# A change to a kernel

A Trainium2 kernel in raw Bass. Each change is traced through the code before it is run; then its result is given, and at the end why.

## The inputs

From the reference program:

~~~python
D_MODEL = 1024
BATCH = 1
SEQ = 512
DEPTH = 1
NSA_HEADS = 16
NSA_KV_GROUPS = 2
NSA_HEADS_PER_GROUP = NSA_HEADS // NSA_KV_GROUPS
NSA_HEAD_DIM = 64
CMP_BLOCK = 32
CMP_STRIDE = 16
CMP_HIDDEN = 256
SLC_BLOCK = 64
SLC_TOPN = 16
WINDOW = 512
Q_BLOCK = 128
ROPE_THETA = 500000.0
ROPE_DIM = NSA_HEAD_DIM // 4
FORCED_SCORE = 1.0e4
RET_HEADS = 8
RET_KEY_DIM = 64
RET_VAL_DIM = 128
RET_CHUNK = 128
RET_ROPE_THETA = 10000.0
D_FF = 2816
EPS = 1e-6
GN_EPS = 1e-5
NEG_INF = -1e30
NSA_Q_W = NSA_HEADS * NSA_HEAD_DIM
NSA_KV_W = NSA_KV_GROUPS * NSA_HEAD_DIM
NSA_GATE_W = 3 * NSA_HEADS
RET_QK_W = RET_HEADS * RET_KEY_DIM
RET_V_W = RET_HEADS * RET_VAL_DIM
IN_WIDTHS = (NSA_Q_W, NSA_KV_W, NSA_KV_W, NSA_KV_W, NSA_KV_W, NSA_KV_W, NSA_KV_W,
             NSA_GATE_W, RET_QK_W, RET_QK_W, RET_V_W, RET_V_W, 2 * D_MODEL)
D_IN = sum(IN_WIDTHS)
CHUNK = 64
D_MIX = D_MODEL
DIFF_HEADS = 4
DIFF_QK_DIM = 64
DIFF_V_DIM = 2 * DIFF_QK_DIM
DIFF_WIDTH = DIFF_HEADS * DIFF_V_DIM
def setup_inputs(seed=0):
    out = dict(first_inputs(seed))
    for name, value in second_inputs(seed + 1).items():
        if name != "x":
            out[name + "_2"] = value
    return out
def setup_inputs(seed=0):
    import zlib
    import numpy as np
    out = dict(_drawn_inputs(seed))
    spreads = {}
    factors = {'ffn1_norm': 5.458,
     'mix_norm': 4.074,
     'cmp_pos_emb': 3.727,
     'ret_gn_gain': 8.0,
     'ffn2_norm': 7.522,
     'final_norm': 2.933,
     'rel_bias_2': 3.162,
     'ada_b_2': 4.879,
     'norm_g_2': 3.673,
     'diff_q_norm_2': 8.0,
     'diff_k_norm_2': 8.0,
     'diff_lambda_2': 5.944,
     'diff_sub_norm_2': 4.576,
     'mla_q_a_norm_2': 8.0,
     'mla_kv_a_norm_2': 8.0,
     'w_uq_2': 3.551,
     'w_uk_2': 3.914,
     'mla_q_norm_2': 8.0,
     'mla_k_norm_2': 8.0}
    for name, (base, spread) in spreads.items():
        noise = np.random.default_rng([zlib.crc32(name.encode()), seed]).standard_normal(out[name].shape)
        drawn = base * np.exp(spread * noise) if base else spread * noise
        out[name] = __import__('jax').numpy.asarray(drawn.astype(out[name].dtype))
    for name, factor in factors.items():
        out[name] = (out[name] * factor).astype(out[name].dtype)
    return out
~~~

## The kernel

This version passes the check below. Parts that the changes do not touch are left out, as marked.

~~~python
from contextlib import ExitStack
import math
import numpy as np
import concourse.bass as bass
from concourse import mybir
F32 = mybir.dt.float32
F32R = mybir.dt.float32r
BF16 = mybir.dt.bfloat16
I32 = mybir.dt.int32
ALU = mybir.AluOpType
ACT = mybir.ActivationFunctionType
AX = mybir.AxisListType.X
P = 128
S = 512
# ... lines 15 to 23 left out
HEADS = 16
GROUPS = 2
DH = 64
NCMP = (S - 32) // 16 + 1
NCP = 32
NROW = 2 * NCP
T2W = 2 * 512 + 16
RH = 8
SCALE = DH ** -0.5
# ... lines 33 to 58 left out
def constants():
# ... lines 60 to 97 left out
    decay = np.where(d[None] >= 0, np.exp(np.maximum(d, 0)[None] * lg[:, None, None]), 0.0) * SCALE
    return c, decay.astype(np.float32)
def build(nc, A, out):
    ctx = ExitStack()
    with ctx:
        ctx.enter_context(nc.allow_non_contiguous_dma(reason="short vectors of one number a feature"))
        names = {}
        def sem(name):
            if name not in names:
                names[name] = ctx.enter_context(nc.semaphore(name))
            return names[name]
        base = [16512]
        def at(name, shape, dt, offset=None):
            size = int(np.prod(shape[1:])) * 4
            if offset is None:
# ... lines 113 to 158 left out
        mask = at("mask", [P, S], F32, N0 + 32 * KB)
# ... lines 160 to 172 left out
        kcr = at("kcr", [P, GROUPS, NCP], F32, N0 + 45 * KB + 512)
        vcz = at("vcz", [P, 4, GROUPS, DH], F32, ARENA + 78 * KB)
        pTc = at("pTc", [P, NT, 4, P], F32, N0 + 16 * KB)
        sc = [at(f"sc{i}", [P, HEADS, NCP], F32, N0 + (34 + 2 * i) * KB) for i in range(2)]
# ... lines 177 to 245 left out
        bank = [ctx.enter_context(nc.psum_tensor(f"bank{i}", [P, S], F32)) for i in range(8)]
# ... lines 247 to 322 left out
        acc_after = []
        for i, name in enumerate(names_in_order):
            s1 = first_slab[names_in_order[i + 1]] if i + 1 < len(names_in_order) else len(slabs)
            a1 = first_acc[names_in_order[i + 1]] if i + 1 < len(names_in_order) else n_acc[0]
            ns = s1 - first_slab[name]
            acc_after += [first_acc[name] + (a1 - first_acc[name]) // ns * (j + 1) for j in range(ns)]
        landed, per_slot = [], [0, 0]
        for s, (parts, kt, w) in enumerate(slabs):
            per_slot[s % 2] += 16 * len(parts)
            landed.append(per_slot[s % 2])
        def slab_view(buf, s):
            _, kt, w = slabs[s]
            return buf[:, 0:kt * w].rearrange("p (k w) -> p k w", k=kt)
        s_raw = [sem(f"w_landed{i}") for i in range(2)]
        s_hi, s_lo, s_used = sem("w_hi_ready"), sem("w_lo_ready"), sem("w_used")
        acc_full, acc_free = sem("acc_full"), sem("acc_free")
        block = ctx.enter_context(nc.Block())
        Z_ORDER = [4, 5, 6, 7, 0, 1, 2, 3]
        N_ROWS = 2 + 2 * NT
        row_bank = lambda b: bank[6 + b % 2]
        rows_of = lambda v: v.rearrange("(k p) -> k p", p=P)
        row_of = lambda v: v.rearrange("(k p) -> k p", k=1)
        VECS = [(g, rows_of(v)) for g, v in (
            (G_F1, A["ffn1_norm"][0]), (G_MIX, A["mix_norm"][0]), (G_F2, A["ffn2_norm"][0]), (G_FIN, A["final_norm"]),
            (G_N2, A["norm_g_2"][0]), (G_C, A["c_2"][0]), (G_ADAB, A["ada_b_2"][0]), (G_QA, A["mla_q_a_norm_2"][0]),
            (G_KVA, A["mla_kv_a_norm_2"][0]), (G_SUB, A["diff_sub_norm_2"][0]),
            (G_QN, A["mla_q_norm_2"][0, 0:128]), (G_KN, A["mla_k_norm_2"][0, 0:128]))]
        VECS += [(G_GN, A["ret_gn_gain"][0]), (G_LAM + 4, rows_of(A["mla_q_a_norm_2"][0]))]
        HALF_VECS = [(G_DQ, row_of(A["diff_q_norm_2"][0])), (G_DK, row_of(A["diff_k_norm_2"][0])),
                     (G_QP, row_of(A["mla_q_norm_2"][0, 128:192])), (G_KP, row_of(A["mla_k_norm_2"][0, 128:192])),
                     (G_LAM, A["diff_lambda_2"][0])]
        N_VEC_DMAS = len(VECS) - 1 + 2 * len(HALF_VECS)
# ... lines 355 to 364 stand in the diff
        score_bank = lambda u: bank[2 * (u % 2):2 * (u % 2) + 2] if u < U0 else bank[2 - 2 * (u % 2):4 - 2 * (u % 2)]
        FIRST = [min(u for u in range(U0) if UNITS[u][0] == hp) for hp in range(8)]
        FULL_AT = {COMPRESSED: 0}
        for hp in range(1, 8):
            FULL_AT[max(u for u in range(U0) if UNITS[u][0] == hp)] = hp
        attended = lambda u: u + 1 - sum(1 for w in UNITS[:u + 1] if w[0] is None)
        @block.sync
        def _(sp):
            def load(dst, src, name):
                sp.dma_start(dst, src).then_inc(sem(name), 16)
            def load_x(half):
                q = slice(half * D // 2, (half + 1) * D // 2)
                for t in range(NT):
                    load(xin[:, t, q], A["x"][0, t * P:(t + 1) * P, q], f"xin_landed{half}")
            load(cst[:, 0:2 * P], A["consts"][:, 0:2 * P], "ident_landed")
            load_x(0)
            for s, (parts, kt, w) in enumerate(slabs):
                if s == 1:
                    load_x(1)
                if s == 2:
                    for g, v in VECS[1:]:
                        load(vrow[g:g + v.shape[0], :], v, "vec_landed")
                    for g, v in HALF_VECS:
                        for r0 in (0, 64):
                            load(vrow[g:g + v.shape[0], r0:r0 + 64], v, "vec_landed")
                    load(cst[:, 2 * P:], A["consts"][:, 2 * P:], "const_landed")
                if s >= 2:
                    sp.wait_ge(s_hi, s - 1)
                    sp.wait_ge(s_lo, s - 1)
                v = slab_view(w_raw[s % 2], s)
                for k0, k1, c0, c1, src in parts:
                    dst = v[:, k0:k1, c0:c1]
# ... lines 397 to 418 left out
                if s == first_slab["zg"] + 1:
                    for i in range(2):
                        sp.wait_ge(sem(f"bias_stored{i}"), 128)
                    for h in range(4):
                        for t in range(NT):
                            if h:
                                sp.wait_ge(sem("nm_ready"), 80 + 4 * h - 3 + t)
                            else:
                                sp.wait_ge(sem("s_full"), U0 + 8)
# ... lines 428 to 447 left out
        def _(pool):
            def weigh(u):
                hp, t, br = UNITS[u]
# ... lines 451 to 454 left out
            for u in range(U0):
                if UNITS[u][0] is not None:
# ... lines 457 to 463 left out
        def tick(ins, name):
            ins.then_inc(sem(name), 1)
            count[name] = count.get(name, 0) + 1
            return count[name]
# ... lines 468 to 478 left out
        def _(act):
# ... lines 480 to 490 left out
            def each_slab(name, tile_work, per_slab, first=0):
# ... lines 492 to 494 left out
                for s in range(n):
                    if s >= first:
# ... lines 497 to 546 left out
            def norm_square(src):
# ... lines 548 to 550 left out
                tick(act.activation(nsq[q % 4][:, :], src, ACT.Square), "ssq")
            def norm_sqrt(sums, batch, parts, scale):
                act.wait_ge(sem("smm"), sums)
# ... lines 554 to 556 left out
                tick(ins, "sstd")
# ... lines 558 to 577 left out
            def ffn(f, n):
                def gate(i, a):
                    if f == "ffn2" and a < first_acc["ffn2_down0"]:
                        prepare(i)
                    if i % 2 == 0:
                        m = count.get("act_gate", 0)
                        act.wait_ge(acc_free, a + 1)
                        tick(act.activation(silu[m % 2][:, :], silu[m % 2][:, :], ACT.Silu), "act_gate")
# ... lines 586 to 592 left out
                                act.wait_ge(sem("win_ready"), 2)
                                act.wait_ge(sem("hid_ready"), 2 * KF)
                            if 2 <= i < 6:
                                signs(4 * i - 7)
                                signs(4 * i - 5)
                        continue
                    each_slab(f"{f}_down{half}", tile_done(n) if half else nothing, 1)
            def signs(i):
                if i >= EARLY + STEPS:
                    act.wait_ge(sem("bmm"), i - STEPS + 1)
                b = STEP_ORDER[i % 8] + i // 8 * 8
                act.activation(step_of(i)[:, :], posb, ACT.Sign, bias=tsig[:, b:b + 1]).then_inc(sem("sign_ready"), 1)
            def prepare(i):
                if i == 7:
                    act.wait_ge(sem("lam_sum"), 1)
                    act.activation(lamt[:, 2:4], bank[7][:, 0:2], ACT.Exp).then_inc(sem("lam_exp"), 1)
                if i == 15:
                    act.wait_ge(sem("ang_ready"), 1)
                    act.activation(sinM, ang[0][:, :], ACT.Sin)
                    act.activation(cosM, ang[1][:, :], ACT.Sin).then_inc(sem("trig_ready"), 1)
                if i == 17:
                    act.wait_ge(sem("root_in"), 1)
                    act.activation(col[:, G_ROOT:G_ROOT + KD], col[:, G_ROOT:G_ROOT + KD], ACT.Sqrt).then_inc(sem("root_ready"), 1)
            ffn("ffn1", 1)
            big_norm(1)
            each_slab("qk", nothing, 2, 1)
            def vg(i, a):
                act.wait_ge(sem("rst_ready"), 1)
                act.wait_ge(acc_full, a + 1)
                act.activation(gates[:, i, :], bank[a % 4][:, 256:304], ACT.Sigmoid, scale=col[:, G_RST + i:G_RST + i + 1]).then_inc(sem("gates_ready"), 1)
            each_slab("vg", vg, 2)
            def exps(u, b, n, maps, scale):
# ... lines 625 to 630 stand in the diff
                                          accum_out=mstat[:, u % 2, 4 + i:5 + i])
                last.then_inc(sem("p_exp"), 1)
            def evac(u, n, maps):
                act.wait_ge(sem("pt_full"), u + 1)
                if u >= 2:
                    act.wait_ge(sem("pv_done"), attended(u - 2))
                for i in range(maps):
                    last = act.activation(PTm[u % 2][:, i, 0:n], bank[4 + i][:, 0:n], ACT.Copy)
                last.then_inc(sem("pt_evac"), 1)
            def exps1(u):
                hp, t, br = UNITS[u]
                if hp is not None:
                    exps(u, 0, (t + 1) * P, 2, -1.0)
                    return
                seen = sc[t % 2][:, :, 0:8 * t + 8]
                act.wait_ge(sem("cmp_in"), t + 1)
                act.activation(seen, seen, ACT.Exp, scale=SCALE).then_inc(sem("p_exp"), 1)
            def evac1(u):
                hp, t, br = UNITS[u]
                if hp is not None:
                    evac(u, (t + 1) * P, 2)
                    return
                act.wait_ge(sem("pt_full"), u + 1)
                act.activation(pTc[:, t, :, :].rearrange("p j q -> p (j q)"), bank[4][:, :], ACT.Copy).then_inc(sem("pt_evac"), 1)
            exps1(0)
# ... lines 656 to 665 stand in the diff
                for h in (2 * p, 2 * p + 1):
                    act.activation(rv[:, :, h * P:(h + 1) * P], bank[6 + h % 2][:, :].rearrange("p (t n) -> p t n", t=NT), ACT.Square)
                for h in (2 * p, 2 * p + 1):
                    act.activation(ro[:, h, :], bank[6 + h % 2][:, :], ACT.Copy).then_inc(sem("r_o"), 1)
            def value_rows(i, a):
                s, t = i // 4, i % 4
                act.wait_ge(acc_full, a + 1)
                act.wait_ge(acc_free, a)
                if s:
                    act.wait_ge(sem("rv_ready"), i - 3)
                for e in range(2):
                    ins = act.activation(rv[:, t, s * 256 + e * P:s * 256 + e * P + P], bank[a % 4][:, e * P:e * P + P], ACT.Copy,
                                         scale=col[:, G_RST + t:G_RST + t + 1], accum_out=rsum[:, t, e:e + 1])
                ins.then_inc(acc_free, 1)
                if s >= 2 and t == 0:
                    pair_moments(s - 2)
            each_slab("rv", value_rows, 4)
            def rg(i, a):
                if i < 2:
                    pair_moments(2 + i)
                if i:
                    act.wait_ge(acc_free, a)
                    act.activation(rsil[(i - 1) % 4][:, :], rsil[(i - 1) % 4][:, :], ACT.Silu).then_inc(sem("rg_ready"), 1)
                if i == 1:
                    act.wait_ge(sem("r_sums"), 1)
                    act.activation(rstd[:, :], bank[4][:, :], ACT.Sqrt, bias=col[:, G_GNEPS:G_GNEPS + 1], scale=1.0 / P).then_inc(sem("r_std"), 1)
            each_slab("rg", rg, 2)
            rg(RH, first_acc["merge"])
            def merge(i, a):
                if i % 2 == 0:
                    j = i // 2
                    act.wait_ge(acc_free, a + 1)
# ... lines 698 to 704 left out
            def bias_out(t):
# ... lines 706 to 708 left out
                act.activation(bout[t % 2][:, :], bank[6 + t % 2][:, :], ACT.Copy, scale=1.0 / SCALE).then_inc(sem("bias_out"), 1)
# ... lines 710 to 760 left out
                    act.wait_ge(sem("rope_done"), 22)
# ... lines 762 to 775 left out
            def diff_values(i, a):
# ... lines 777 to 779 left out
                if i == 7:
                    exps(U0, 0, S, 1, -1.0)
# ... lines 782 to 800 left out
            def weigh_second_map(v):
                u = U0 + v
# ... lines 803 to 805 left out
            for v in range(len(UNITS2)):
                if UNITS2[v][0] == 0:
                    weigh_second_map(v)
                if v + 1 < len(UNITS2):
                    exps(U0 + 1 + v, 0, S, 2 - UNITS2[v + 1][0], -1.0)
                evac(U0 + v, S, 1)
# ... lines 812 to 832 left out
        def _(pe):
# ... lines 834 to 847 left out
            def mm3(o, l, r, first, last):
                pe.matmul(o, l[0], r[0], start=first, stop=False)
                pe.matmul(o, l[0], r[1], start=False, stop=False)
                return pe.matmul(o, l[1], r[0], start=False, stop=last)
# ... lines 852 to 893 left out
            def norm_sum(weights, quarter, start, stop, again=False):
# ... lines 895 to 898 left out
                if not again:
                    tick(ins, "smm")
            def widen(batch, quarter, row, n=1):
# ... lines 902 to 905 left out
                elif j >= 3:
# ... lines 907 to 912 left out
                tick(ins, "wide_full")
            def rotate(src, which, n=S):
                j = count.get("rope_mm", 0)
                if j >= 2:
                    pe.wait_ge(sem("rope_done"), j - 1 if j < 19 else j)
                tick(pe.matmul(rope_bank(j)[:, 0:n], cst[:, which:which + P], src, start=True, stop=True), "rope_mm")
# ... lines 919 to 992 left out
            for i in range(6):
# ... lines 994 to 998 left out
                for j in range(2):
                    feature_tile(wh, wl, 0, KD, slice(j * P, (j + 1) * P), (h_hi, h_lo))
                    m = 2 * i + j - 1
                    if m == 1:
                        pe.wait_ge(sem("rs_ready"), 2)
                        for t in range(NT):
                            ins = pe.matmul(bank[6][:, t:t + 1], rsx[0:1, t * P:(t + 1) * P], ones[0:1, 0:1], start=True, stop=True)
                        ins.then_inc(sem("rst_full"), 1)
                        pe.wait_ge(acc_free, first_acc["qk"] + 1)
                        rotate(qT[:, 0, :], C_ROTN)
                    if m < 8:
                        pe.wait_ge(acc_free, first_acc["qk"] + m + 1)
                        rotate(qT[:, m, :], C_ROTN)
                    elif m == 10:
                        pe.wait_ge(acc_free, first_acc["qk"] + m + 1)
                        rotate(kv_s[:, 0, :], C_ROTN)
            a0 = acc_at[0]
            for half in range(2):
                wh, wl = use_slab()
                for t in range(NT):
                    if half == 0:
                        pe.wait_ge(acc_free, a0 + t - 3)
                    tokens = slice(t * P, (t + 1) * P)
                    for k in range(4):
                        ins = mm3(bank[(a0 + t) % 4][:, 0:304], (h_hi[:, 4 * half + k, tokens], h_lo[:, 4 * half + k, tokens]),
                                  (wh[:, k, :], wl[:, k, :]), half == 0 and k == 0, half == 1 and k == 3)
                    if half:
                        close_acc(ins)
                    if (half, t) == (0, 2):
                        pe.wait_ge(acc_free, first_acc["qk"] + 12)
                        rotate(kv_s[:, 1, :], C_ROTN)
                    if (half, t) == (1, 1):
                        pe.wait_ge(sem("cmp_landed"), 16 * 9)
                        pe.wait_ge(sem("rst_ready"), 1)
# ... lines 1033 to 1045 stand in the diff
                    ins = pe.transpose(bank[7][:, 256 + c * P:256 + c * P + P], hid[:, c * P:(c + 1) * P], ident)
                ins.then_inc(sem("hidT_full"), 1)
            def compressed():
                pe.wait_ge(sem("hidT_ready"), 5)
                for c in range(2):
                    pe.matmul(bank[7][:, 0:64], w2[:, 0, c, :], hidT[:, c, 0, :, :], start=c == 0, stop=c == 1)
                for g in range(GROUPS):
                    for c in range(2):
                        ins = pe.matmul(bank[7][:, 128 + 64 * g:192 + 64 * g], hrep[:, c, g, :, :],
                                        w2[:, 1, c, 0:64], start=c == 0, stop=c == 1)
                ins.then_inc(sem("cmp_kv"), 1)
            def scores(u):
                hp, t, br = UNITS[u]
                if u >= 2:
                    pe.wait_ge(sem("p_exp"), u - 1)
                if hp is None:
                    pe.wait_ge(sem("rope_done"), 11)
                    for m in range(8):
                        ins = pe.matmul(bank[2 * (u % 2)][:, 2 * m * NCP:2 * (m + 1) * NCP], qT[:, m, t * P:(t + 1) * P],
                                        kcz[:, :, m // 4, :], start=True, stop=True)
                    ins.then_inc(sem("s_full"), 1)
                    return
                n, g = (t + 1) * P, hp // 4
                for e in range(2):
                    r = slice(64 * e, 64 * e + 64)
                    ins = pe.matmul(bank[2 * (u % 2) + e][:, 0:n], qT[r, hp, t * P:(t + 1) * P], kz[r, br, g, 0:n],
                                    start=True, stop=True)
                ins.then_inc(sem("s_full"), 1)
            def turn(u, blocks, maps):
                pe.wait_ge(sem("p_ready"), attended(u))
                if u:
                    pe.wait_ge(sem("pt_evac"), u)
# ... lines 1078 to 1080 left out
                    for b in range(blocks):
                        ins = pe.transpose(bank[4 + i][:, b * P:(b + 1) * P], Pm[u % 2][:, i, b * P:(b + 1) * P], ident)
                ins.then_inc(sem("pt_full"), 1)
            def turn1(u):
                hp, t, br = UNITS[u]
                if hp is not None:
                    turn(u, t + 1, 2)
                    return
                pe.wait_ge(sem("cmp_p"), t + 1)
                pe.wait_ge(sem("pt_evac"), u)
                for j in range(4):
                    ins = pe.transpose(bank[4][:, j * P:(j + 1) * P], sc[t % 2][:, 4 * j:4 * j + 4, :], ident)
                ins.then_inc(sem("pt_full"), 1)
            def values(u):
                hp, t, br = UNITS[u]
                place = lambda e, t: bank[6 + hp % 2][64 * e:64 * e + 64, t * P:(t + 1) * P]
                if hp is not None:
                    pe.wait_ge(sem("pt_evac"), u + 1)
                    if u >= 2 and (t, br) == (0, 0):
                        pe.wait_ge(sem("o_free"), hp - 1)
                    c = 128 * br + 64 * (hp // 4)
                    for b in range(t + 1):
                        for e in range(2):
                            ins = pe.matmul(place(e, t), vtok[:, b, c:c + 64], PTm[u % 2][:, e, b * P:(b + 1) * P],
                                            start=u in FIRST and b == 0, stop=False)
                    ins.then_inc(sem("pv_done"), 1)
                if u in FULL_AT:
                    hp = FULL_AT[u]
                    if hp == 0:
                        pe.wait_ge(sem("pt_evac"), u + 1)
                    for t in range(NT):
                        for e in range(2):
# ... lines 1113 to 1132 stand in the diff
            for i in range(4):
                wh, wl = use_slab()
                for j in range(2):
                    feature_tile(wh, wl, 0, KD, slice(j * P, (j + 1) * P), (h_hi, h_lo))
                    m = 2 * i + j - 1
                    if m >= 0:
                        pe.wait_ge(acc_free, first_acc["rqk"] + m + 1)
                        rotate((rq, rk)[m // 4][:, m % 4, :], C_ROTR)
            def r_scores(i):
                p, kb = i // 4, i % 4
                if i == 0:
                    pe.wait_ge(sem("rope_done"), 19)
                else:
                    pe.wait_ge(sem("r_m"), 2 * i)
                for e in range(2):
                    q = slice(64 * e, 64 * e + 64)
                    ins = pe.matmul(bank[4 + e][:, 0:S - kb * P], rk[q, p, kb * P:(kb + 1) * P], rq[q, p, kb * P:S], start=True, stop=True)
                ins.then_inc(sem("r_s"), 1)
            def r_values(i):
                p, kb = i // 4, i % 4
                pe.wait_ge(sem("r_m"), 2 * i + 2)
                pe.wait_ge(sem("rv_ready"), i + 1)
                if kb == 0 and p:
                    pe.wait_ge(sem("r_o"), 2 * p)
                for e in range(2):
                    h = 2 * p + e
                    ins = pe.matmul(bank[6 + e][:, kb * P:S], rv[:, kb, h * P:(h + 1) * P], rS[2 * (i % 2) + e][:, 0:S - kb * P],
                                    start=kb == 0, stop=kb == 3)
                ins.then_inc(sem("r_pv"), 1)
            def r_step(i):
                if i < 16:
                    r_scores(i)
# ... lines 1165 to 1220 left out
            def bias_four():
# ... lines 1222 to 1224 left out
                for _ in range(4):
# ... lines 1226 to 1231 left out
                    second = g // 4
                    if g % 4 == 3:
                        for part in range(3):
                            for q in range(4):
                                b = i - 3 + q
                                ins = pe.matmul(bank[6 + t % 2][32 * q:32 * q + 32, :], step_w[3 * (b % 2) + part][:, 16 - 16 * second:48 - 16 * second],
                                                step_of(b)[:, :], start=second + part == 0, stop=second == 1 and part == 2)
# ... lines 1239 to 1255 left out
                        pe.wait_ge(sem("rope_done"), 20)
# ... lines 1257 to 1279 left out
                    pe.wait_ge(sem("rope_done"), 22)
# ... lines 1281 to 1329 left out
            def scores2(v):
                kind, h, t = UNITS2[v]
                u, q = U0 + v, slice(UNITS2[v][2] * P, UNITS2[v][2] * P + P)
# ... lines 1333 to 1337 left out
                elif t == 0:
# ... lines 1339 to 1351 left out
            def values2(v):
                kind, h, t = UNITS2[v]
                u, i = U0 + v, v // 4
# ... lines 1355 to 1370 left out
            for v in range(len(UNITS2)):
                if v + 2 < len(UNITS2):
                    scores2(v + 2)
                turn(U0 + v, NT, 1)
# ... lines 1375 to 1379 left out
            pe.wait_ge(sem("pt_evac"), U0 + len(UNITS2))
# ... lines 1381 to 1407 left out
            for half in range(2):
                a0 = acc_at[0]
                for part in range(2):
                    wh, wl = use_slab()
                    for t in range(NT):
# ... lines 1413 to 1416 left out
                        tokens = slice(t * P, (t + 1) * P)
                        for k in range(4):
# ... lines 1419 to 1421 left out
                            ins = mm3(bank[(a0 + t) % 4][:, :], (z_hi[:, m, tokens], z_lo[:, m, tokens]), (wh[:, k, :], wl[:, k, :]),
# ... lines 1423 to 1426 left out
        def _(dve):
            def done(ins, name="dve_seq"):
                dve.wait_ge(sem(name), tick(ins, name))
# ... lines 1430 to 1439 left out
            def weights_low(quarter=None):
# ... lines 1441 to 1445 left out
                if quarter is not None and quarter < 3:
# ... lines 1447 to 1450 left out
                if quarter is not None:
# ... lines 1452 to 1461 left out
            def low(n, k):
                g = (G_F1, G_MIX, G_F2)[n] + k
                dve.wait_ge(sem("h_hi_ready"), n * KD + k + 1)
                tick(dve.scalar_tensor_tensor(h_lo[:, k, :], x[:, k, :], col[:, g:g + 1], h_hi[:, k, :], ALU.mult, ALU.subtract), "h_ready")
            def add_square(n, k):
                s_, t_ = (sq_w, sqsum_w) if n == 2 else (sq, sqsum)
                dve.wait_ge(sem("dve_seq"), count.get("dve_seq", 0))
# ... lines 1469 to 1490 left out
            def final_norm():
                def low3(k):
                    dve.wait_ge(sem("h_hi_ready"), 3 * KD + k + 1)
                    tick(dve.tensor_sub(h_lo[:, k, :], hn[k % 4][:, :], h_hi[:, k, :]), "h_ready")
                dve.wait_ge(sem("token_std"), 1)
                for k in range(KD):
# ... lines 1497 to 1499 left out
                    tick(dve.scalar_tensor_tensor(hn[k % 4][:, :], std[:, :], col[:, G_MOD + k:G_MOD + k + 1], xg[:, k, :], ALU.mult, ALU.add), "hn_ready")
# ... lines 1501 to 1507 left out
            def rope(src, cos, sin, dsts, n=None):
                j = count.get("rope_done", 0)
                w = tmp[:, :] if n is None else tmp[:, 0:n]
                w2_ = tmp2[:, :] if n is None else tmp2[:, 0:n]
                b = rope_bank(j)[:, :] if n is None else rope_bank(j)[:, 0:n]
                if n is not None:
                    w, w2_, b = (z.rearrange("p (g n) -> p g n", g=GROUPS)[:, :, 0:NCMP] for z in (w, w2_, b))
                done(dve.tensor_mul(w, src, cos))
                dve.wait_ge(sem("rope_mm"), j + 1)
# ... lines 1517 to 1536 left out
            tick(dve.tensor_copy(col[:, G_F1:G_F1 + KD], bank[6][:, 0:KD]), "cols_ready")
# ... lines 1538 to 1545 left out
            for k in range(4, KD):
                dve.wait_ge(sem("h_hi_ready"), k + 1)
                tick(dve.scalar_tensor_tensor(h_lo[:, k, :], bank[k][:, :], col[:, G_F1 + k:G_F1 + k + 1], h_hi[:, k, :], ALU.mult, ALU.subtract), "h_ready")
# ... lines 1549 to 1558 left out
            def modulate(i):
# ... lines 1560 to 1563 left out
                if i >= 2:
                    dve.wait_ge(sem("ada_used"), i - 1)
                    tick(dve.scalar_tensor_tensor(half, ada_w[i % 3][:, :], sc_f[:, i // 2:i // 2 + 1], half, ALU.mult, ALU.add), "ada_used")
                else:
                    tick(dve.tensor_scalar(half, ada_w[i % 3][:, :], sc_f[:, 0:1], None, ALU.mult), "ada_used")
            def prepare(m):
# ... lines 1570 to 1583 left out
                if m == 2:
# ... lines 1585 to 1594 left out
                    for z in (a0, a1):
                        ins = dve.tensor_scalar(z, z, PI32, -PI32, ALU.min, ALU.max)
                        done(ins, "ang_ready" if z is a1 else "dve_seq")
# ... lines 1598 to 1632 left out
            def steps(i):
# ... lines 1634 to 1636 left out
                tick(dve.tensor_scalar(step_of(i)[:, :], posb, thr[:, b:b + 1], None, ALU.is_ge), "step_ready")
# ... lines 1638 to 1682 left out
                     [(kz[64 * e:64 * e + 64, i, g, :], (64 * g, 64 * g + 64)) for g in range(GROUPS) for e in range(2)])
            for j in range(12):
                scale_tile((qT[:, j, :] if j < 8 else (kv_c, kv_s)[(j - 8) // 2][:, j % 2, :]))
                freed()
                if j % 2:
                    weights_low()
                if j == 1:
                    dve.wait_ge(sem("rst_full"), 1)
                    done(dve.tensor_copy(col[:, G_RST:G_RST + NT], bank[6][:, 0:NT]), "rst_ready")
                if 1 <= j <= 8:
                    rope(qT[:, j - 1, :], cosN, sinN, [(qT[:, j - 1, :], (0, P))])
                if j == 9:
                    for i in range(2):
                        for g in range(GROUPS):
                            q = 64 * g
                            tick(dve.tensor_copy(T2[0:64, i, S * g:S * g + S], kv_c[q:q + 64, i, :]), "T2_ready")
                            tick(dve.tensor_copy(T2[64:128, i, S * g:S * g + S - 1], kv_c[q:q + 64, i, 1:S]), "T2_ready")
                    tick(dve.memset(T2[:, :, 2 * S:T2W], 0.0), "T2_ready")
                if j == 11:
                    rope_key(0)
            rope_key(1)
            for t in range(NT):
                dve.wait_ge(sem("gates_ready"), t + 1)
                scale_rows(vtok[:, t, :], t, 256)
                if t == 1:
                    dve.wait_ge(sem("posT_full"), 1)
                    done(dve.tensor_copy(posT[:, :], bank[6][:, 0:16]), "posT_ready")
            freed()
            weights_low()
            done(dve.memset(hidT[:, :, :, :, :], 0.0))
            done(dve.memset(vcz[:, :, :, :], 0.0))
            done(dve.memset(mask[:, 0:S - P], 0.0))
# ... lines 1715 to 1722 stand in the diff
                done(dve.tensor_mul(gl[0][:, :], gl[0][:, :], hid[:, :]), "gelu_in")
            def gelu_out():
                dve.wait_ge(sem("gelu_tanh"), 1)
                done(dve.scalar_tensor_tensor(hid[:, :], gl[1][:, :], 1.0, hid[:, :], ALU.add, ALU.mult), "hid_cmp_ready")
            def hidden_rows():
                dve.wait_ge(sem("hidT_full"), 1)
# ... lines 1729 to 1734 stand in the diff
                dve.wait_ge(sem("cmp_kv"), 1)
                done(dve.tensor_copy(kcr[:, :, :], bank[7][:, 0:64].rearrange("p (g n) -> p g n", g=2)), "kcr_ready")
                for j in range(4):
                    q = slice(32 * j, 32 * j + 32)
                    done(dve.tensor_copy(vcz[q, j, :, :], bank[7][q, 128:256].rearrange("p (g d) -> p g d", g=2)))
            def compressed_rope():
                ends = [cst[:, c + 31:c + S:16].unsqueeze(1).to_broadcast([P, GROUPS, NCMP]) for c in (C_COSN, C_SINN)]
                turned = bank[7][:, 0:64].rearrange("p (g n) -> p g n", g=GROUPS)[:, :, 0:NCMP]
                a, b = (z[:, :, 0:NCMP] for z in kct)
                done(dve.tensor_mul(a, kcr[:, :, 0:NCMP], ends[0]))
                dve.wait_ge(sem("rope_mm"), 11)
                done(dve.tensor_mul(b, turned, ends[1]))
                for e in range(2):
                    r = slice(64 * e, 64 * e + 64)
                    done(dve.tensor_add(kcz[r, e, :, 0:NCMP], a[r], b[r]), "rope_done" if e else "dve_seq")
            def cmp_peaks(u, t):
                n = 8 * t + 8
                s_ = sc[t % 2][:, :, 0:n]
                add = cst[:, C_CADD + t * NCP:C_CADD + t * NCP + n].unsqueeze(1).to_broadcast([P, HEADS, n])
                dve.wait_ge(sem("s_full"), u + 1)
                if t >= 2:
                    dve.wait_ge(sem("pt_full"), UNITS.index((None, t - 2, None)) + 1)
                done(dve.tensor_add(s_, bank[2 * (u % 2)][:, :].rearrange("p (h n) -> p h n", h=HEADS)[:, :, 0:n], add))
                done(dve.reduce_max(sstat[:, 0, :], s_, AX))
                done(dve.tensor_sub(s_, s_, sstat[:, 0, :].unsqueeze(2).to_broadcast([P, HEADS, n])), "cmp_in")
            def cmp_weigh(u, t):
                n = 8 * t + 8
                s_ = sc[t % 2][:, :, 0:n]
                dve.wait_ge(sem("p_exp"), u + 1)
                if t == 0:
                    done(dve.tensor_mul(s_, s_, cst[:, C_CM01:C_CM01 + n].unsqueeze(1).to_broadcast([P, HEADS, n])))
                done(dve.reduce_sum(sstat[:, 1, :], s_, AX))
                if t == 0:
                    done(dve.tensor_scalar(sstat[:, 1, :], sstat[:, 1, :], 1e-20, None, ALU.max))
                done(dve.reciprocal(sstat[:, 2, :], sstat[:, 1, :]))
                done(dve.tensor_mul(sstat[:, 2, :], sstat[:, 2, :], gates[:, t, 0:48:3]))
                done(dve.tensor_mul(s_, s_, sstat[:, 2, :].unsqueeze(2).to_broadcast([P, HEADS, n])), "cmp_p")
            def neg_scores(u, i, n, add, scale):
                s_ = score_bank(u)[i][:, 0:n]
# ... lines 1774 to 1787 stand in the diff
            def pair_high(hp):
                dve.wait_ge(sem("pair_full"), hp + 1)
                done(dve.tensor_copy(a_hi[:, hp, :], bank[6 + hp % 2][:, :]))
            def pair_low(hp):
                done(dve.tensor_sub(a_lo[:, hp, :], bank[6 + hp % 2][:, :], a_hi[:, hp, :]), "o_free")
            def weigh_second(u):
                hp, t, br = UNITS[u]
                g1 = 6 * hp + 4 + br
                p_ = Pm[u % 2][:, 1, 0:(t + 1) * P]
                dve.wait_ge(sem("sum_ready"), attended(u))
                tick(dve.tensor_scalar(p_, p_, mstat[:, u % 2, 7:8], gates[:, t, g1:g1 + 1], ALU.mult, ALU.mult), "p1_ready")
# ... lines 1799 to 1824 stand in the diff
            weights_low()
            cosR, sinR = cst[:, C_COSR:C_COSR + S], cst[:, C_SINR:C_SINR + S]
            def rope_r(j):
                r = (rq, rk)[j // 4][:, j % 4, :]
                rope(r, cosR, sinR, [(r, (0, P))])
            for j in range(8):
                scale_tile((rq, rk)[j // 4][:, j % 4, :])
                freed()
                if j % 2:
                    weights_low()
                if j:
                    rope_r(j - 1)
            def centre(i):
                s, t = i // 4, i % 4
                acc_at[0] += 1
                v = rv[:, t, s * 256:(s + 1) * 256].rearrange("p (e n) -> p e n", e=2)
                freed()
                tick(dve.scalar_tensor_tensor(v, rsum[:, t, :].unsqueeze(2).to_broadcast([P, 2, P]), -1.0 / P, v, ALU.mult, ALU.add), "rv_ready")
            def decays(i):
                p, kb = i // 4, i % 4
                n = S - kb * P
                dve.wait_ge(sem("r_s"), i + 1)
                if i >= 2:
                    dve.wait_ge(sem("r_pv"), i - 1)
                for e in range(2):
                    d = (2 * p + e) % 4
                    if kb == 0:
                        dve.wait_ge(sem(f"dec_landed{d}"), 16 * (p // 2 + 1))
                    tick(dve.tensor_mul(rS[2 * (i % 2) + e][:, 0:n], bank[4 + e][:, 0:n], dec[d][:, 0:n]), "r_m")
            for i in range(16):
                centre(i)
                if i == 0:
# ... lines 1857 to 1917 left out
            def spread(what, i):
# ... lines 1919 to 1923 left out
                elif what == "q":
# ... lines 1925 to 1927 left out
            def low_part(h, i):
# ... lines 1929 to 1932 left out
                elif i == 1:
                    ins = dve.tensor_sub(k_lo[:, h, :], kn[:, h, :], k_hi[h])
                elif i == 2:
# ... lines 1936 to 1938 left out
                tick(ins, "head_split")
            def evacuate(dst, t=None):
# ... lines 1941 to 1944 left out
                if t is not None:
                    acc_at[0] += 1
                elif slot < 10 or slot in (16, 17):
# ... lines 1948 to 1950 left out
                if t is None:
# ... lines 1952 to 2007 left out
            def peaks2(v):
                kind, h, t = UNITS2[v]
                u = U0 + v
# ... lines 2011 to 2014 left out
                ins = neg_scores(u, 0, S, add, (SCALE, MLA_SCALE)[kind])
                if UNITS2[v - 1][0] == 0 and v >= 16:
                    lam_sums(v - 1)
                if kind == 0:
                    ins = neg_scores(u, 1, S, add, SCALE)
                tick(ins, "nm_ready")
            def lam_sums(v):
                u = U0 + v
                dve.wait_ge(sem("p_exp"), u + 1)
                done(dve.reciprocal(mstat[:, u % 2, 6:8], mstat[:, u % 2, 4:6]))
                tick(dve.tensor_scalar(mstat[:, u % 2, 7:8], mstat[:, u % 2, 7:8], neglam, None, ALU.mult), "sum_ready")
            def weigh2(v):
                kind = UNITS2[v][0]
                u = U0 + v
                p0 = Pm[u % 2][:, 0, :]
                if kind == 0:
                    dve.wait_ge(sem("map1_ready"), v - 15)
                    tick(dve.scalar_tensor_tensor(p0, p0, mstat[:, u % 2, 6:7], Pm[u % 2][:, 1, :], ALU.mult, ALU.add), "p_ready")
                    return
                sums(u, 1)
                dve.wait_ge(sem("sum_ready"), attended(u))
                tick(dve.tensor_scalar(p0, p0, mstat[:, u % 2, 6:7], None, ALU.mult), "p_ready")
            peaks2(0)
            peaks2(1)
            for v in range(len(UNITS2)):
# ... lines 2040 to 2045 left out
                elif v + 1 < len(UNITS2):
# ... lines 2047 to 2054 left out
            for i, m in enumerate(Z_ORDER):
# ... lines 2056 to 2065 left out
                if i < 4:
                    for k in (2 * i, 2 * i + 1):
                        tick(dve.tensor_scalar(gate_diag[:, k, :], ident, col[:, G_MOD + 16 + k:G_MOD + 17 + k], None, ALU.mult), "diag_ready")
# ... lines 2069 to 2100 left out
~~~

## The check

Each version is built for the chip and then run in the instruction-level simulator with its race detector on. The run must end, and the outputs must be finite and agree with the reference within bounds. A version can fail by a data race, a semaphore race, a deadlock, NaN or inf, wrong values, a read of memory that it has not written, or a refusal by the build. The simulator fills memory that was never written with NaN and refuses most reads of bytes that still belong to an earlier tile.

## Change 1, to the kernel above

~~~diff
--- before.py
+++ after.py
@@ -355,10 +355,11 @@
         pair_units = lambda hp, ts: [(hp, t, br) for t in ts for br in range(2)]
         second = pair_units(1, (3, 2, 1, 0))
         UNITS = pair_units(0, range(NT))
+        UNITS += second[:2]
         for t in range(NT):
-            UNITS += [(None, t, None), second[t]]
-        COMPRESSED = len(UNITS) - 2
-        UNITS += second[4:]
+            UNITS += [second[2 + t], (None, t, None)]
+        COMPRESSED = len(UNITS) - 1
+        UNITS += second[6:]
         for hp in range(2, 8):
             UNITS += pair_units(hp, range(NT))
         U0 = len(UNITS)
@@ -625,6 +626,8 @@
                 act.wait_ge(sem("nm_ready"), attended(u))
                 if u >= 2:
                     act.wait_ge(sem("pt_full"), u - 1)
+                else:
+                    act.wait_ge(sem("w1v_used"), u + 1)
                 for i in range(maps):
                     last = act.activation(Pm[u % 2][:, i, 0:n], score_bank(u)[i][:, 0:n], ACT.Exp,
                                           bias=mstat[:, u % 2, 2 + i:3 + i], scale=scale,
@@ -656,10 +659,10 @@
             for u in range(U0):
                 if u + 1 < U0:
                     exps1(u + 1)
-                if u == 0:
+                evac1(u)
+                if u == 2:
                     act.wait_ge(sem("gelu_in"), 1)
                     act.activation(gl[1][:, :], gl[0][:, :], ACT.Tanh, scale=0.7978845608028654).then_inc(sem("gelu_tanh"), 1)
-                evac1(u)
             each_slab("rqk", nothing, 2)
             def pair_moments(p):
                 act.wait_ge(sem("r_pv"), 4 * p + 4)
@@ -1033,13 +1036,13 @@
                         pe.transpose(bank[6][:, 0:16], pos_tok[:, :], ident[0:16, 0:16]).then_inc(sem("posT_full"), 1)
             pe.wait_ge(sem("posT_ready"), 1)
             pe.wait_ge(sem("T2_ready"), 9)
-            for c in range(16):
+            def compress(c, first=False, last=False):
                 for pos in range(2):
                     for i in range(2):
                         w = w1[:, c, :] if i == 0 else w1v[0][:, c, :] if c < 8 else w1v[c // 4 - 1][:, c % 4, :]
                         tokens = posT[:, c:c + 1].to_broadcast([P, NROW]) if pos else T2[:, i, 2 * c:2 * c + 16 * (NROW - 1) + 1:16]
-                        ins = pe.matmul(bank[7][64 * i:64 * i + NROW, 0:256], tokens, w, start=c + pos == 0, stop=c + pos == 16)
-            ins.then_inc(sem("cmp_hid"), 1)
+                        ins = pe.matmul(bank[7][64 * i:64 * i + NROW, 0:256], tokens, w, start=first and pos == 0, stop=last and pos == 1)
+                return ins
             def turn_hidden():
                 pe.wait_ge(sem("hid_cmp_ready"), 1)
                 for c in range(2):
@@ -1113,20 +1116,31 @@
                             h = 2 * hp + e
                             ins = pe.matmul(place(e, t), vcz[:, h % 4, hp // 4, :], pTc[:, t, h // 4, :], start=False, stop=t == NT - 1)
                     ins.then_inc(sem("pair_full"), 1)
+            for c in range(8, 12):
+                ins = compress(c, first=c == 8)
+            ins.then_inc(sem("w1v_used"), 1)
             pe.wait_ge(acc_free, first_acc["rqk"])
             scores(0)
             scores(1)
+            for c in range(8):
+                ins = compress(c)
+            ins.then_inc(sem("w1v_used"), 1)
             for u in range(U0):
                 if u + 2 < U0:
                     scores(u + 2)
                 turn1(u)
                 if u:
                     values(u - 1)
-                if u == 1:
+                if u < 2:
+                    for c in (12 + 2 * u, 13 + 2 * u):
+                        ins = compress(c, last=c == 15)
+                    if u == 1:
+                        ins.then_inc(sem("cmp_hid"), 1)
+                if u == 3:
                     turn_hidden()
-                if u == 2:
+                if u == 6:
                     compressed()
-                if u == 4:
+                if u == 7:
                     pe.wait_ge(sem("kcr_ready"), 1)
                     rotate(kcr[:, :, :], C_ROTN, 64)
             values(U0 - 1)
@@ -1715,8 +1729,6 @@
             done(dve.tensor_copy(mask[:, S - P:S], cst[:, C_CAUS:C_CAUS + P]))
             def gelu_in():
                 dve.wait_ge(sem("cmp_hid"), 1)
-                for i in range(2):
-                    done(dve.memset(sc[i][:, :, :], 0.0))
                 done(dve.tensor_copy(hid[:, :], bank[7][:, 0:256]))
                 done(dve.tensor_mul(gl[0][:, :], hid[:, :], hid[:, :]))
                 done(dve.tensor_scalar(gl[0][:, :], gl[0][:, :], 0.044715, 1.0, ALU.mult, ALU.add))
@@ -1729,6 +1741,7 @@
                 for i in range(2):
                     turned = bank[7][:, 256:512].rearrange("p (c i g n) -> p c i g n", c=2, i=2, g=2)[:, :, i, :, 0:NCMP]
                     done(dve.tensor_scalar(hidT[:, :, i, :, 0:NCMP], turned, 0.5, None, ALU.mult), "dve_seq" if i else "hidT_ready")
+            def hidden_copies():
                 for j in range(4):
                     done(dve.tensor_copy(hrep[:, :, :, j, :], hidT[:, :, 1, :, :]), "hidT_ready")
             def compressed_rows():
@@ -1774,14 +1787,18 @@
                 return dve.tensor_tensor_reduce(s_, s_, add, -scale, 3.0e38, ALU.add, ALU.min, mstat[:, u % 2, 2 + i:3 + i])
             def peaks(u):
                 hp, t, br = UNITS[u]
+                front = u - 1 if u and u != 4 and UNITS[u - 1][0] is not None else None
                 if hp is None:
+                    if front is not None:
+                        sums(front, 2)
                     cmp_peaks(u, t)
                     return
                 n = (t + 1) * P
                 dve.wait_ge(sem("s_full"), u + 1)
-                for i in range(2):
-                    ins = neg_scores(u, i, n, mask[:, S - n:S], SCALE)
-                tick(ins, "nm_ready")
+                neg_scores(u, 0, n, mask[:, S - n:S], SCALE)
+                if front is not None:
+                    sums(front, 2)
+                tick(neg_scores(u, 1, n, mask[:, S - n:S], SCALE), "nm_ready")
             def sums(u, maps):
                 dve.wait_ge(sem("p_exp"), u + 1)
                 tick(dve.reciprocal(mstat[:, u % 2, 6:6 + maps], mstat[:, u % 2, 4:4 + maps]), "sum_ready")
@@ -1799,26 +1816,40 @@
             dve.wait_ge(sem("gates_ready"), 4)
             peaks(0)
             peaks(1)
-            gelu_in()
             for u in range(U0):
                 if UNITS[u][0] is None:
                     cmp_weigh(u, UNITS[u][1])
                 else:
-                    sums(u, 2)
-                    weigh_second(u)
-                if u - 3 in FULL_AT:
+                    if u == U0 - 1:
+                        sums(u, 2)
+                    if u != 3:
+                        weigh_second(u)
+                if u == 2:
+                    sums(3, 2)
+                    weigh_second(3)
+                    gelu_in()
+                if u == 4:
+                    hidden_rows()
+                if u == 5:
+                    hidden_copies()
+                if u - 2 == COMPRESSED:
+                    pair_high(0)
+                elif u - 3 in FULL_AT and FULL_AT[u - 3]:
                     pair_high(FULL_AT[u - 3])
-                if u - 4 in FULL_AT:
+                if u - 3 == COMPRESSED:
+                    pair_low(0)
+                elif u - 4 in FULL_AT and FULL_AT[u - 4]:
                     pair_low(FULL_AT[u - 4])
                 if u + 2 < U0:
                     peaks(u + 2)
-                if u == 0:
+                if u == 2:
                     gelu_out()
-                if u == 1:
-                    hidden_rows()
-                if u == 3:
+                if u == 6:
+                    for i in range(2):
+                        done(dve.memset(sc[i][:, :, :], 0.0))
+                if u == 7:
                     compressed_rows()
-                if u == 5:
+                if u == 8:
                     compressed_rope()
             pair_high(7)
             pair_low(7)
~~~

### Trace

1. Hunks in order.
- `UNITS`: two pair-1 units come before the first compressed unit, and `COMPRESSED` becomes the last index.
- `exps`: for u<2 it waits on the new semaphore `w1v_used`.
- ACT loop: `Tanh` moves from u==0 to u==2, after `evac1`.
- PE: the 16 compression steps into bank 7 become `compress(c)`, run as 8-11, scores(0), scores(1), 0-7, then 12-15 in trips 0 and 1.
- PE loop: `turn_hidden`, `compressed` and the `kcr` rotation move to u==3, 6 and 7 (old 1, 2, 4).
- DVE `gelu_in`: the `sc` memsets leave.
- `hidden_rows` is split; `hidden_copies` is new.
- DVE `peaks`: `sums` of the preceding unit moves inside.
- DVE loop: new trips for every compression stage, and `pair_high(0)`/`pair_low(0)` one trip closer behind `COMPRESSED`.

2. `UNITS` by hand: u0-7 are pair 0; u8=(1,3,0), u9=(1,3,1), u10=(1,2,0), u11=(None,0), u12=(1,2,1), u13=(None,1), u14=(1,1,0), u15=(None,2), u16=(1,1,1), u17=(None,3), u18=(1,0,0), u19=(1,0,1), and u20 starts pair 2. `COMPRESSED`=17, and `FULL_AT` holds 17→0 and 19→1. `FIRST[1]`=8, so bank 7's `start` for pair 1 falls in values(8), on each half of the partitions.

3. Is the split accumulation group sound? `start=first and pos == 0` is true only for c=8, pos 0, once per 64-partition half, and stop is at c=15, pos 1. Between them PE writes banks 0-3 (scores), 4-5 (turn) and 6 (values(0)). A `first_mm` clears only its own bank and quadrants, as the Trainium skill's PSUM page states, so bank 7 keeps its bits. The sum only changes order.

4. `w1v_used`: 1 after c=8..11, 2 after c=0..7. exps(0) waits for 1 and exps(1) for 2; both increments are issued before PE trip 0, and scores(0), scores(1) do not need exps. No cycle arises. The placement of `w1v` and `Pm` is left out. `w1v[2]`, read in trips 0 and 1, is not covered by `w1v_used`; whether it overlaps anything written then cannot be told.

5. `sums` coverage. peaks(1) runs sums(0), which needs p_exp 1; exps(0) needs nm_ready 1 and w1v_used 1, both available. peaks(2) runs sums(1), peaks(3) runs sums(2). peaks(4) has front None, and sums(3) plus weigh_second(3) run in DVE trip 2. peaks(5) runs sums(4). At u11, 13, 15 and 17 sums(10), (12), (14) and (16) run before `cmp_peaks`; peaks(12), (14), (16) and (18) have none; the last trip runs sums(U0-1). Each unit appears once and in order, so `sum_ready` equals `attended(u)`.

6. Deadlock around trip 2? DVE sums(3) needs p_exp 4: exps(3) opens ACT trip 2, with nm_ready 4 from peaks(3) and pt_full 2 from turn(1). `gelu_in` needs cmp_hid, issued in PE trip 1 after values(0), which needs pt_evac 1. ACT `Tanh` follows evac(2), which needs turn(2); that needs p1_ready of u2, ticked in DVE trip 2 before `gelu_in`. `gelu_out` then follows. PE trip 3 `turn_hidden` and DVE trip 4 `hidden_rows` chain forward. No circular wait.

7. hidT: `hidden_rows` ticks `hidT_ready` once, `hidden_copies` four times: 5, which `compressed` in PE trip 6 awaits. Bank 7 columns 256:512 are fully read by then, since each op is a `done`.

8. `sc` memset in DVE trip 6: the first use is peaks(11), in trip 9 on the same engine, after a `done`. The bytes are written before the transposes read all 32 columns. This still follows cmp_hid.

9. `compressed_rows` against the rotation. DVE trip 7 ends with
`done(dve.tensor_copy(kcr..., bank[7][:, 0:64]...), "kcr_ready")`, then for four j
`done(dve.tensor_copy(vcz[q, j, :, :], bank[7][q, 128:256]...))`.
So `kcr_ready` becomes 1 before any of the four reads of bank 7 columns 128:256 has begun. PE trip 7 ends with `pe.wait_ge(sem("kcr_ready"), 1)` and `rotate(kcr[:, :, :], C_ROTN, 64)`. Its j is 10; `rope_bank` is left out, but `compressed_rope` reads `turned = bank[7][:, 0:64]` after `rope_mm` 11, so this matmul writes bank 7 on all 128 partitions.

10. Does anything else hold PE until the `vcz` copies end? PE trip 7: scores(9) waits p_exp 8. turn(7) waits p_ready, which follows sums(7) run in peaks(8), DVE trip 6; its second map follows weigh_second(7), at the head of DVE trip 7. values(6) waits pt_evac 7. `rotate` itself waits `rope_done` 9, where 10 have been ticked. All of these precede `compressed_rows`. Only `kcr_ready` remains, and it fires too early.

11. How was this closed before? Old DVE placed `compressed_rows` at the end of trip 3 and the rotation was in PE trip 4, after turn1(4). turn(4) waited for `p_ready` 5, hence for sums(4), run in DVE trip 4 after all four `vcz` copies were `done`. The old order came from that one-trip gap. Moving the stages to 7 and 7, with sums pulled ahead into `peaks`, removes it.

12. Columns 0:64 and 128:256 are disjoint, so are the bytes safe? The PSUM page says TensorE writing and VectorE reading one bank and quadrant together raises `PSUM_COLLISION` even at disjoint columns, and that guarding goes by bank, not address. Nothing orders the pair.

13. Bank 7 afterwards: values(8) runs in PE trip 9 after turn(9), whose second map needs weigh_second(9) in DVE trip 9, after `compressed_rope` in trip 8. The `p1_ready` wait itself is in left-out lines. scores(11) waits rope_done 11, ticked in DVE trip 8.

14. Pair 0 hand-off: pair_full 1 comes in PE trip 18; `pair_high(0)` is DVE trip 19, `pair_low(0)` trip 20. values(20) waits o_free 1. The `elif` guards skip value 0, so nothing runs twice.

15. Weighing: semaphore counts, accumulation and unit order hold. The printed fault is step 9: a matmul into bank 7 released by `kcr_ready` while VectorE still has four reads of bank 7 to make. It is unordered on every run. The unseen aliasing of `w1v[2]` ranks behind it. The forecast is a PSUM bank conflict, reported as a data race.

Verdict before the run: it fails with a data race (chance of passing: 14 in 100).

### Result

The version failed with a data race.

~~~text
PsumBankConflict: PSUM bank conflict (core 0): PE WRITE(bank7) and the earlier DVE READ(bank7) both use PSUM bank 7, partitions 0-31, and nothing orders them: the earlier instruction is DVE instruction #369 and engine PE is only synchronized with DVE instructions through #368.
Prior Instruction I-13342 : DVE TensorCopy wait:S[kcr_ready]>=1 out=[dt.float32@vcz_115_set:[[512, 32], [1, 128]]] in=[dt.float32@bank7_set+128:[[512, 32], [1, 128]]]  update:S[dve_seq]++1
Current Instruction I-5447 :  PE Matmult wait:S[rope_done]>=9 out=[dt.float32@bank7_set:[[512, 128], [1, 64]]] in=[dt.float32@kcr_114_set:[[64, 128], [1, 64]], dt.float32@cst_49_set+256:[[3336, 128], [1, 128]]] start_tensor_calc=True stop_tensor_calc=True tile_size=(128, 128) tile_position=(0, 0)  update:S[rope_mm]++1
~~~

## Trying a fix

Step 9 found it: DVE #369 is the first `vcz` copy, on partitions 0-31, while `kcr_ready` covers only #368, the `kcr` copy. PE's `bank7` matmul is the rotation. The repair ticks `kcr_ready` after all bank 7 reads; copying `kcr` last keeps both trips.

~~~diff
--- before.py
+++ after.py
@@ -1747,8 +1747,8 @@
             def compressed_rows():
                 dve.wait_ge(sem("cmp_kv"), 1)
-                done(dve.tensor_copy(kcr[:, :, :], bank[7][:, 0:64].rearrange("p (g n) -> p g n", g=2)), "kcr_ready")
                 for j in range(4):
                     q = slice(32 * j, 32 * j + 32)
                     done(dve.tensor_copy(vcz[q, j, :, :], bank[7][q, 128:256].rearrange("p (g d) -> p g d", g=2)))
+                done(dve.tensor_copy(kcr[:, :, :], bank[7][:, 0:64].rearrange("p (g n) -> p g n", g=2)), "kcr_ready")
             def compressed_rope():
                 ends = [cst[:, c + 31:c + S:16].unsqueeze(1).to_broadcast([P, GROUPS, NCMP]) for c in (C_COSN, C_SINN)]
~~~

Each `vcz` copy is `done` before the `kcr` copy starts, so `kcr_ready` 1 now stands for all five reads of bank 7. Counts stay the same, and no `vcz` copy needs the rotation, so no cycle arises. Before `values(8)` writes bank 7, `scores(11)` waits for `rope_done` 11. The remaining risk is a later fault that the first one hid, such as overlap of left-out placements in the compressed units. Chance of passing: 86 in 100.

The patched version passed the check.

The run confirms that the raised order ends the conflict and that nothing later in the simulated run fails; the patched version was not run on a chip. The patch cures the fault: the four `vcz` reads end before `kcr_ready` rises, and both stages keep trip 7. It gives up the overlap of the rotation with those copies. Moving the rotation to PE trip 8 is another place, not tested. Its order after the copies would rest on `weigh_second(8)` and a left-out `p1_ready` wait. A later trip would deadlock, since `scores(11)` in trip 9 waits for `rope_done` 11, which needs the rotation.

## Why change 1 failed

PSUM is guarded by bank and quadrant, not by address, as the Trainium skill's PSUM page states. Before the change one trip lay between the copies and the rotation, and `turn1(4)` waited for a `p_ready` that likely rested on `sums(4)`, issued after all four copies. On hardware the conflict matters when the two accesses overlap in time; this kernel was not run on one.

The trace in hindsight. Step 9 decided it, with step 11 naming the lost protection; the message confirms step 9 and the `rope_done` 9 of step 10, and says nothing of the old order.

Step 10 claims more than the printed code shows in "All of these precede `compressed_rows`". It holds for `pt_evac` 7: `exps(8)` follows `evac(6)` on ACT, and `sums(8)`, run in `peaks(9)` just before that function, waits for `p_exp` 9. For the `p_ready` 8 that `turn(7)` awaits, the raising line is left out, and nothing printed orders it before `compressed_rows`. No printed line ties it to the `vcz` copies either, and the message shows that the gap stayed open; the conclusion stands.

Step 1 miscounts: three pair-1 units, u8 to u10, come before the first compressed unit, not two, as step 2's own list shows. Step 2's unit layout, the five `hidT_ready` ticks and the trips 19 and 20 for pair 0 recount correctly.

Steps 6, 10, 11 and 13 lean on left-out `p1_ready` and `p_ready` lines, step 9 on `rope_bank`. Step 13 also names `rope_done` 11 for `scores(11)`, which orders `values(8)` after `compressed_rope` without the left-out `p1_ready` wait. The doubt about `w1v[2]` rests on left-out placement. The patched version leaves that placement alone and passed, so the check found no such fault in the simulator.

To carry over. When pipeline stages are moved to other loop trips, check that some wait still orders each TensorE write after the last VectorE or ScalarE access before it to that PSUM bank and quadrant, other columns included. An order that came only from a trip's distance and another unit's wait can be lost by the move.
